# First up-projection weight load of the MLP stage moved into the output-mixing stage: buffer placement, semaphore lifetime and load ordering

A Trainium2 kernel in raw Bass, reviewed for correctness before it was run.

## The reference

~~~python
import math
import jax, jax.numpy as jnp
from jax import lax
import numpy as np
D_MODEL = 1024
BATCH = 1
SEQ = 2048
DEPTH = 1
HEAD_DIM = 64
FOX_HEADS = 8
FOX_WIDTH = FOX_HEADS * HEAD_DIM
DIFF_HEADS = 4
DIFF_V_DIM = 2 * HEAD_DIM
DIFF_WIDTH = DIFF_HEADS * DIFF_V_DIM
DIFF_QK_WIDTH = DIFF_HEADS * 2 * HEAD_DIM
MIX_WIDTH = FOX_WIDTH + DIFF_WIDTH
D_FF = 4 * D_MODEL
Q_BLOCK = 128
RMS_EPS = 1e-6
FORGET_BIAS_INIT = 3.0
LAMBDA_INIT_STD = 0.1
IN_SPLITS = (FOX_WIDTH, FOX_WIDTH, FOX_WIDTH, FOX_HEADS, DIFF_QK_WIDTH, DIFF_QK_WIDTH, DIFF_WIDTH)
IN_COLS = sum(IN_SPLITS)
kernel_name = "hybrid_fox_diffattn_block"
def rmsnorm(x, g):
    xf = x.astype(jnp.float32)
    y = xf * lax.rsqrt(jnp.mean(xf * xf, axis=-1, keepdims=True) + RMS_EPS)
    return (y * g.astype(jnp.float32)).astype(x.dtype)
def lambda_init_fn(layer_idx):
    return 0.8 - 0.6 * math.exp(-0.3 * layer_idx)
def alibi_slopes(n_heads):
    return jnp.asarray(2.0 ** (-8.0 * np.arange(1, n_heads + 1) / n_heads), dtype=jnp.float32)
def sweep_query_blocks(step, seq):
    n_blocks = seq // Q_BLOCK
    out = lax.map(step, jnp.arange(n_blocks))
    out = jnp.moveaxis(out, 0, 1)
    return out.reshape(out.shape[0], seq, out.shape[-1])
def causal_positions(i, seq):
    q_pos = i * Q_BLOCK + jnp.arange(Q_BLOCK)
    k_pos = jnp.arange(seq)
    return q_pos, k_pos, k_pos[None, :] <= q_pos[:, None]
def forgetting_attention(q, k, v, f_logit):
    B, S, H, Dh = q.shape
    scale = Dh ** -0.5
    c = jnp.cumsum(jax.nn.log_sigmoid(f_logit.astype(jnp.float32)), axis=1)
    c = jnp.transpose(c, (0, 2, 1))
    def step(i):
        start = i * Q_BLOCK
        q_i = lax.dynamic_slice_in_dim(q, start, Q_BLOCK, axis=1)
        c_i = lax.dynamic_slice_in_dim(c, start, Q_BLOCK, axis=2)
        _, _, mask = causal_positions(i, S)
        s = jnp.einsum('bqhd,bkhd->bhqk', q_i, k).astype(jnp.float32) * scale
        s = s + c_i[..., :, None] - c[..., None, :]
        s = jnp.where(mask, s, -jnp.inf)
        p = jax.nn.softmax(s, axis=-1)
        o = jnp.einsum('bhqk,bkhd->bqhd', p.astype(v.dtype), v)
        return o.reshape(B, Q_BLOCK, H * Dh)
    return sweep_query_blocks(step, S)
def differential_attention(q, k, v, lam, g_sub, lam_init):
    B, S, H, _, Dh = q.shape
    Dv = v.shape[-1]
    scale = Dh ** -0.5
    slopes = alibi_slopes(H)
    def step(i):
        start = i * Q_BLOCK
        q_i = lax.dynamic_slice_in_dim(q, start, Q_BLOCK, axis=1)
        q_pos, k_pos, mask = causal_positions(i, S)
        dist = (q_pos[:, None] - k_pos[None, :]).astype(jnp.float32)
        bias = -slopes[:, None, None] * dist
        s = jnp.einsum('bqhnd,bkhnd->bhnqk', q_i, k).astype(jnp.float32) * scale
        s = s + bias[None, :, None]
        s = jnp.where(mask, s, -jnp.inf)
        p = jax.nn.softmax(s, axis=-1)
        a = p[:, :, 0] - lam * p[:, :, 1]
        o = jnp.einsum('bhqk,bkhd->bqhd', a.astype(v.dtype), v)
        o = rmsnorm(o, g_sub) * (1.0 - lam_init)
        return o.reshape(B, Q_BLOCK, H * Dv)
    return sweep_query_blocks(step, S)
def setup_inputs(seed: int = 0) -> dict:
    key = jax.random.key(seed)
    ks = jax.random.split(key, 16)
    f32 = jnp.float32
    def gain(k, n):
        return 1.0 + 0.02 * jax.random.normal(k, (DEPTH, n), f32)
    return {
        "x": jax.random.normal(ks[0], (BATCH, SEQ, D_MODEL), f32),
        "g_pre_mix": gain(ks[1], D_MODEL),
        "w_in": jax.random.normal(ks[2], (DEPTH, D_MODEL, IN_COLS), f32) * D_MODEL ** -0.5,
        "b_forget": FORGET_BIAS_INIT + 0.1 * jax.random.normal(ks[3], (DEPTH, FOX_HEADS), f32),
        "lambda_q1": LAMBDA_INIT_STD * jax.random.normal(ks[4], (DEPTH, HEAD_DIM), f32),
        "lambda_k1": LAMBDA_INIT_STD * jax.random.normal(ks[5], (DEPTH, HEAD_DIM), f32),
        "lambda_q2": LAMBDA_INIT_STD * jax.random.normal(ks[6], (DEPTH, HEAD_DIM), f32),
        "lambda_k2": LAMBDA_INIT_STD * jax.random.normal(ks[7], (DEPTH, HEAD_DIM), f32),
        "g_subln": gain(ks[8], DIFF_V_DIM),
        "w_out": jax.random.normal(ks[9], (DEPTH, MIX_WIDTH, D_MODEL), f32) * MIX_WIDTH ** -0.5,
        "g_post_mix": gain(ks[10], D_MODEL),
        "g_pre_mlp": gain(ks[11], D_MODEL),
        "w_up": jax.random.normal(ks[12], (DEPTH, D_MODEL, D_FF), f32) * D_MODEL ** -0.5,
        "w_down": jax.random.normal(ks[13], (DEPTH, D_FF, D_MODEL), f32) * D_FF ** -0.5,
        "g_post_mlp": gain(ks[14], D_MODEL),
    }
def reference(x, g_pre_mix, w_in, b_forget, lambda_q1, lambda_k1, lambda_q2, lambda_k2,
              g_subln, w_out, g_post_mix, g_pre_mlp, w_up, w_down, g_post_mlp):
    B, S, _ = x.shape
    split_idx = [int(v) for v in np.cumsum(IN_SPLITS)[:-1]]
    for l in range(DEPTH):
        h = rmsnorm(x, g_pre_mix[l])
        proj = jnp.einsum('bsd,dc->bsc', h, w_in[l])
        fq, fk, fv, f_logit, dq, dk, dv = jnp.split(proj, split_idx, axis=-1)
        f_logit = f_logit + b_forget[l]
        fox = forgetting_attention(
            fq.reshape(B, S, FOX_HEADS, HEAD_DIM),
            fk.reshape(B, S, FOX_HEADS, HEAD_DIM),
            fv.reshape(B, S, FOX_HEADS, HEAD_DIM),
            f_logit)
        lam_init = lambda_init_fn(l)
        lam = (jnp.exp(jnp.sum(lambda_q1[l].astype(jnp.float32) * lambda_k1[l].astype(jnp.float32)))
               - jnp.exp(jnp.sum(lambda_q2[l].astype(jnp.float32) * lambda_k2[l].astype(jnp.float32)))
               + lam_init)
        diff = differential_attention(
            dq.reshape(B, S, DIFF_HEADS, 2, HEAD_DIM),
            dk.reshape(B, S, DIFF_HEADS, 2, HEAD_DIM),
            dv.reshape(B, S, DIFF_HEADS, DIFF_V_DIM),
            lam, g_subln[l], lam_init)
        mix = jnp.einsum('bsc,cd->bsd', jnp.concatenate([fox, diff], axis=-1), w_out[l])
        x = x + rmsnorm(mix, g_post_mix[l])
        h = rmsnorm(x, g_pre_mlp[l])
        u = jnp.square(jax.nn.relu(jnp.einsum('bsd,df->bsf', h, w_up[l])))
        x = x + rmsnorm(jnp.einsum('bsf,fd->bsd', u, w_down[l]), g_post_mlp[l])
    return x
_drawn_inputs = setup_inputs
def setup_inputs(seed=0):
    import zlib
    import numpy as np
    out = dict(_drawn_inputs(seed))
    spreads = {}
    factors = {'b_forget': 23.312,
     'g_subln': 3.849,
     'g_post_mix': 10.567,
     'g_pre_mlp': 37.481,
     'g_post_mlp': 60.904}
    for name, (base, spread) in spreads.items():
        noise = np.random.default_rng([zlib.crc32(name.encode()), seed]).standard_normal(out[name].shape)
        drawn = base * np.exp(spread * noise) if base else spread * noise
        out[name] = __import__('jax').numpy.asarray(drawn.astype(out[name].dtype))
    for name, factor in factors.items():
        out[name] = (out[name] * factor).astype(out[name].dtype)
    return out
~~~

## The kernel before

This version passed the check below.

Parts that the change does not touch are left out, as marked.

~~~python
from collections import defaultdict, namedtuple
from contextlib import ExitStack
import concourse.bass as bass
from concourse import mybir
F32 = mybir.dt.float32
F32R = mybir.dt.float32r
ALU = mybir.AluOpType
ACT = mybir.ActivationFunctionType
AX = mybir.AxisListType
P = 128
D = 1024
S = 2048
KT = D // P
RT = S // P
HD = 64
DFF = 4 * D
EPS = 1e-6
FOX_HEADS = 8
DIFF_HEADS = 4
LAM_INIT = 0.2
LOGIT_COL = 3 * FOX_HEADS * HD
FOX, DIFF = 0, 1
ROOT = D ** -0.5
MASKED = -float(2 ** 100)
def f32(ap):
    return ap.bitcast(F32)
class Room:
    def __init__(self, nc, ctx, stage):
        self.nc, self.ctx, self.stage = nc, ctx, stage
    def sb(self, name, shape, dt=F32):
        return self.ctx.enter_context(self.nc.sbuf_tensor(f"{self.stage}_{name}", shape, dt))
    def ps(self, name, shape):
        return self.ctx.enter_context(self.nc.psum_tensor(f"{self.stage}_{name}", shape, F32))
    def sem(self, name):
        return self.ctx.enter_context(self.nc.semaphore(f"{self.stage}_{name}"))
Job = namedtuple("Job", "what n rb bank out")
def projection_jobs():
# ... lines 38 to 40 left out
    for c in range(2, 16):
# ... lines 42 to 45 left out
        if c % 8 == 7:
            names += [("val", c // 8, t) for t in range(RT)]
    jobs, outs = [], 0
    for m, (what, n, rb) in enumerate(names):
# ... lines 50 to 78 left out
class Lasting:
    def __init__(self, nc, ctx):
        with ExitStack() as first:
            r = Room(nc, first, "pj")
            self.out_sb = r.sb("out_sb", [P, 4, 1024], F32R)
            self.h_early = r.sb("h_early", [P, 2, KT, S // 2], F32R)
        with ExitStack() as second:
            r = Room(nc, second, "at")
            self.p_hi = r.sb("p_hi", [P, 4, 512], F32R)
            self.p_lo = r.sb("p_lo", [P, 4, 512], F32R)
# ... lines 89 to 91 left out
            self.k2 = r.sb("k2", [P, 6, 2, 512], F32R)
        with ExitStack() as third:
            r = Room(nc, third, "mo")
            self.g_post = r.sb("g_post", [P, D])
            self.g_pre = r.sb("g_pre", [P, D])
            self.w_lo_end = r.sb("w_lo_end", [P, 2, D], F32R)
            self.m_hi = r.sb("m_hi", [P, 2, KT, P], F32R)
            self.m_lo = r.sb("m_lo", [P, 2, KT, P], F32R)
            mo = {}
            for name, s in (("y", 0), ("y", 1), ("xin", 0), ("m_raw", 0), ("h_lo", 0), ("h_hi", 0),
                            ("xn", 0), ("xn", 1), ("xin", 1), ("m_raw", 1), ("h_lo", 1), ("h_hi", 1)):
                shape, dt = ([P, D] if name in ("y", "xin", "xn") else [P, KT, P]), F32R if name[0] == "h" else F32
                mo[name, s] = r.sb(f"{name}{s}", shape, dt)
            self.y, self.xin, self.xn, self.m_raw, self.h_hi, self.h_lo = (
                [mo[name, s] for s in range(2)] for name in ("y", "xin", "xn", "m_raw", "h_hi", "h_lo"))
            self.w_raw = [t[:, :] for t in self.y + self.xn] + \
                         [f32(t[:, :, :]).rearrange("p k r -> p (k r)") for t in self.h_hi + self.h_lo]
        r = Room(nc, ctx, "ml")
        self.xres = r.sb("xres", [P, 4, D])
        self.sums = r.sb("y", [P, KT, D])
        self.u_hi = r.sb("u_hi", [P, 2, 2, 1024], F32R)
        self.u_lo = r.sb("u_lo", [P, 2, 2, 1024], F32R)
        r = Room(nc, ctx, "at")
        self.ident_r = r.sb("ident_r", [P, P], F32R)
        self.mask_q = r.sb("mask_q", [P, P], F32R)
        self.mean = r.sb("mean", [P, 1])
        self.half_power = r.sb("half_power", [P, 4])
        self.inverse = r.sb("inverse", [P, 4])
        self.lam_s = r.sb("lam_s", [P, 4])
        self.nlam = r.sb("nlam", [P, 1])
        self.gsub = r.sb("gsub", [P, 1])
        self.stored = [r.sem(f"stored{s}") for s in range(4)]
        self.rows_stored = r.sem("rows_stored")
        self.q_loaded = [r.sem(f"q_loaded{n}") for n in range(2)]
        self.k_loaded = [r.sem(f"k_loaded{n}") for n in range(6)]
        self.o_stored = [r.sem(f"o_stored{s}") for s in range(ORING)]
        self.w_loaded = [r.sem(f"w_loaded{k}") for k in range(KT)]
        self.m_loaded = [r.sem(f"m_loaded{s}") for s in range(2)]
        self.x_loaded = [r.sem(f"x_loaded{s}") for s in range(2)]
    def wait_mixed(self, eng):
        for s in range(ORING):
            eng.wait_ge(self.o_stored[s], 16 * ((4 * 8 + ORING - 1 - s) // ORING))
def turned_tile(t):
    return (t + 4) % RT
def load_query(sp, b, keep, qk, q_rows):
    n, cols = b.qb % 2, slice(512 * b.J, 512 * b.J + 512)
    src = qk[(0 if b.kind == FOX else 8) + b.i, :, :, cols].rearrange("z (s r) n -> z r s n", s=2)
    sp.dma_start(f32(keep.q1[0:64, n]), src[0]).then_inc(keep.q_loaded[n], 16)
    sp.dma_start(f32(keep.q1[64:P, n]), src[1]).then_inc(keep.q_loaded[n], 16)
    sp.dma_start(f32(keep.q2[64:P, n]), src[0]).then_inc(keep.q_loaded[n], 16)
    if b.kind == FOX:
        sp.dma_start(f32(keep.q2[0:4, n]), q_rows[:, 2 * b.i:2 * b.i + 2, cols]).then_inc(keep.q_loaded[n], 16)
    else:
        for s in range(2):
            sp.dma_start(f32(keep.q2[0:4, n, s]), q_rows[:, FOX_HEADS + b.i, cols]).then_inc(keep.q_loaded[n], 16)
def load_keys(sp, u, p, n, keep, qk, k_rows):
    kind, i, cols = u % 2, u // 2, slice(512 * p, 512 * p + 512)
    src = qk[(4 if kind == FOX else 12) + i, :, :, cols].rearrange("z (s r) n -> z r s n", s=2)
    sp.dma_start(f32(keep.k1[0:64, n]), src[0]).then_inc(keep.k_loaded[n], 16)
    sp.dma_start(f32(keep.k1[64:P, n]), src[0]).then_inc(keep.k_loaded[n], 16)
    sp.dma_start(f32(keep.k2[64:P, n]), src[1]).then_inc(keep.k_loaded[n], 16)
    if kind == FOX:
        sp.dma_start(f32(keep.k2[0:4, n]), k_rows[:, 2 * i:2 * i + 2, cols]).then_inc(keep.k_loaded[n], 16)
    else:
        for s in range(2):
            sp.dma_start(f32(keep.k2[0:4, n, s]), k_rows[:, FOX_HEADS + i, cols]).then_inc(keep.k_loaded[n], 16)
def project(nc, keep, x, g_pre_mix, w_in, b_forget, lams, g_subln, qk, vals, q_rows, k_rows):
    H, D4 = FOX_HEADS, DIFF_HEADS
    SEGS = P // H
    SEG = S // SEGS
    XR = 3
    OR = 4
    logits = nc.dram_tensor("logits", [2, H, S], F32).ap()
# ... lines 165 to 179 left out
    carry_job = next(m for m, job in enumerate(jobs) if job.what == "carry")
    early_done = next(m for m, job in enumerate(jobs) if job.what == "val" and job.n == DIFF and job.rb == RT // 2 - 1)
    blocks = attention_blocks()
    early_queries = [next(b for b in blocks if b.qb == q) for q in range(2)]
# ... lines 184 to 192 left out
    with ExitStack() as ctx:
        r = Room(nc, ctx, "pj")
        ident = r.sb("ident", [P, P])
        ss = r.sb("ss", [P, RT])
        ms = r.sb("ms", [P, RT])
        rstd = r.sb("rstd", [P, RT])
        power = r.sb("power", [P, 1])
        eps = r.sb("eps", [P, 1])
# ... lines 201 to 205 left out
        acc = r.ps("acc", [P, 8, 512])
        with ExitStack() as early:
            e_room = Room(nc, early, "pje")
            xin = e_room.sb("xin", [P, XR, D])
            xn = e_room.sb("xn", [P, 2, D])
# ... lines 211 to 237 left out
        w_ready = r.sem("w_ready")
        multiplied = r.sem("multiplied")
        out_hi = r.sem("out_hi")
        evacuated = r.sem("evacuated")
# ... lines 242 to 253 left out
        ROWS = 16 * 16
        GATES = 13
# ... lines 256 to 281 left out
        def _(sp):
# ... lines 283 to 300 left out
            load_piece(1)
            for t in range(5, RT):
                load_x(t)
            load_piece(2)
# ... lines 305 to 318 left out
            sp.wait_ge(rows_stored, ROWS)
            sp.wait_ge(multiplied, early_done + 1)
            sp.wait_ge(cleared, 1)
            load_query(sp, early_queries[0], keep, qk, q_rows)
# ... lines 323 to 327 left out
        def _(pool):
# ... lines 329 to 356 left out
            split_lo(1)
            for t in range(5, RT):
                scale_row(t)
            for t in (keep.ident_r, keep.mask_q):
# ... lines 361 to 392 left out
            for piece in range(2, len(pieces)):
# ... lines 394 to 398 left out
                split_lo(piece)
            pool.wait_ge(multiplied, early_done + 1)
            pool.memset(f32(keep.q2[0:64, :, :, :]), 0.0).then_inc(cleared, 1)
            pool.memset(f32(keep.k2[0:64, :, :, :]), 0.0).then_inc(cleared, 1)
        @block.scalar
        def _(act):
# ... lines 405 to 411 left out
            def split_hi(z):
                what, n, _ = pieces[z]
                act.wait_ge(raw_loaded[z % 2], 16 * (z // 2 + 1))
                if what == "qk" and n >= 2:
                    act.wait_ge(multiplied, last_job["qk", n - 2] + 1)
                elif what == "val0":
                    act.wait_ge(rows_stored, ROWS)
                elif what == "val1":
                    act.wait_ge(multiplied, last_job["val", FOX] + 1)
                hi, _ = split_to(z)
                act.activation(hi, raw[:, z % 2], ACT.Copy).then_inc(w_hi_ready, 1)
# ... lines 423 to 439 left out
            for what, m, lo, hi in sequence:
                if what == "flip":
                    act.wait_ge(flipped, m + 1)
                    act.activation(held(0, m * P, P), pair(m), ACT.Copy).then_inc(h_hi_ready, 1)
                    if m + 3 < RT:
                        square(m + 3)
                    if m in (2, 3):
# ... lines 447 to 451 left out
                if job.out is not None:
                    if job.what != "logit":
                        act.wait_ge(multiplied, m + 1)
                        if job.out >= OR:
                            act.wait_ge(stored[job.out % OR], 16 * (job.out // OR))
# ... lines 457 to 474 left out
        def _(dve):
# ... lines 476 to 489 left out
            for what, m, lo, hi in sequence:
# ... lines 491 to 500 left out
                if job.what == "logit":
                    dve.wait_ge(multiplied, m + 1)
                    if job.out >= OR:
                        dve.wait_ge(stored[job.out % OR], 16 * (job.out // OR))
                    dve.tensor_copy(f32(out_sb[0:2 * H, job.out % OR, 0:512]), acc[0:2 * H, job.bank, :])\
                        .then_inc(evacuated, 1)
                elif job.what == "carry":
                    dve.wait_ge(multiplied, m + 1)
                    dve.tensor_copy(carry[:, :], acc[:, job.bank, 0:1]).then_inc(evacuated, 1)
                    dve.wait_ge(evacuated, m + 1)
# ... lines 511 to 559 left out
        def _(pe):
            pe.wait_ge(const_ready, 4)
            for what, m, lo, hi in sequence:
# ... lines 563 to 571 left out
                if lo == 0:
                    if before[m] is not None:
                        pe.wait_ge(evacuated, before[m] + 1)
                    elif m >= 12:
                        pe.wait_ge(h_ready, RT)
                if job.what == "logit":
                    h_hi, h_lo = (held(z, job.rb * 512, 512) for z in range(2))
# ... lines 579 to 604 left out
                if hi == KT:
                    last.then_inc(multiplied, 1)
PROB_COLUMNS = 141 * 128
PRING = 4
TRING = 3
SETS = 6
ORING = 3
SPREAD_LAG, VAR_LAG, POW_LAG = 2, 3, 5
DVE_TILES = (0,)
# ... lines 614 to 706 left out
RUSH = {"score": -0.98, "max": -0.24, "corr": 0.23, "exp": 0.27, "fix": -0.06, "chain": -0.22, "mix": 0.63,
        "turn": 0.04, "hi": 0.14, "lo": -0.12, "pv": 0.25}
SPREAD, LEAD, EARLY = 1.31, 0.45, 0.94
# ... lines 710 to 720 left out
def attention_steps(blocks, scores, turns):
# ... lines 722 to 853 left out
    return walk.order()
def attend(nc, keep, qk, vals, q_rows, k_rows, mixT, w_out, x):
    blocks = attention_blocks()
    scores = attention_scores(blocks)
# ... lines 858 to 893 left out
    with ExitStack() as ctx:
# ... lines 895 to 955 left out
        def _(sp):
            differential = False
            for what, arg in steps:
# ... lines 959 to 982 left out
                elif what == "store":
                    q, first = arg, pairs[arg][0]
                    sp.wait_ge(x_free, ring_at["spread", q] + 1)
                    sp.dma_start(mixT[first.i + (0 if first.kind == FOX else 4), :, 512 * first.J:512 * first.J + 512],
                                 o_sb[:, q % ORING, :]).then_inc(o_stored[q % ORING], 16)
                elif what == "fetch":
# ... lines 989 to 995 left out
                    else:
                        for s in range(ORING):
                            sp.wait_ge(o_stored[s], 16 * sum(1 for q in range(last_pair[1] + 1) if q % ORING == s))
                        sp.dma_start(keep.m_raw[n][:, :, :],
                                     mixT[:, :, bass.ts(turned_tile(n), P)].rearrange("k p n -> p k n"))\
                          .then_inc(keep.m_loaded[n], 16)
        @block.gpsimd
# ... lines 1003 to 1276 left out
                        last = pe.matmul(out, v[:, 0:P], p_lo[:, ring, t.off:512], start=False, stop=t.end)
                    last.then_inc(p_used, 1)
                elif what == "var":
                    at = ring_at["var", arg]
                    pe.wait_ge(o_squared, diff_no[arg.n] + 1)
                    pe.wait_ge(x_free, at - TRING + 1)
                    for a in range(4):
                        last = pe.matmul(ps_t[:, at % TRING, a:a + 1], o_sq[:, a * P:(a + 1) * P], keep.mean[:, :],
                                         start=True, stop=True)
                    last.then_inc(x_ready, 1)
                elif what == "spread":
                    q, at, first = arg, ring_at["spread", arg], pairs[arg][0]
                    if first.kind == FOX:
                        pe.wait_ge(summed, fox_no[pairs[q][1].n] + 1)
                    else:
                        pe.wait_ge(o_pow, diff_no[first.n] + 1)
                    pe.wait_ge(x_free, at - TRING + 1)
                    for a in range(4):
                        if first.kind == FOX:
                            factors = wide[:, q % 2, a].rearrange("p s r -> p (s r)")
                        else:
                            factors = row[:, q % 2, a:a + 1].to_broadcast([P, P])
                        last = pe.transpose(ps_t[:, at % TRING, a * P:(a + 1) * P], factors, ident)
                    last.then_inc(x_ready, 1)
def mix_out(nc, keep, mixT, x, g_post_mix, g_pre_mlp, x2, h2T, rows_hi, rows_lo):
    with ExitStack() as ctx:
        r = Room(nc, ctx, "mo")
        w_hi = r.sb("w_hi", [P, KT, D], F32R)
        w_lo_begin = r.sb("w_lo_begin", [P, KT - 2, D], F32R)
        w_lo = [w_lo_begin[:, k, :] for k in range(KT - 2)] + [keep.w_lo_end[:, n, :] for n in range(2)]
        w_raw, m_raw, m_hi, m_lo, xin = keep.w_raw, keep.m_raw, keep.m_hi, keep.m_lo, keep.xin
        y, xn, h_hi, h_lo, g_post, g_pre = keep.y, keep.xn, keep.h_hi, keep.h_lo, keep.g_post, keep.g_pre
        ident = f32(keep.ident_r[:, :])
        w_loaded, m_loaded, x_loaded = keep.w_loaded, keep.m_loaded, keep.x_loaded
        power = r.sb("power", [P, 1])
        eps = r.sb("eps", [P, 1])
        ss = r.sb("ss", [P, 2, RT])
        rstd = r.sb("rstd", [P, 2, RT])
        acc = r.ps("acc", [P, 2, D])
        flip = r.ps("flip", [P, 2, D])
        const_ready = r.sem("const_ready")
        gains_loaded = r.sem("gains_loaded")
        w_hi_ready = r.sem("w_hi_ready")
        w_ready = r.sem("w_ready")
        m_hi_ready = r.sem("m_hi_ready")
        m_ready = r.sem("m_ready")
        multiplied = r.sem("multiplied")
        ss_ready = r.sem("ss_ready")
        rstd_step = r.sem("rstd_step")
        y_step = r.sem("y_step")
        xn_ready = r.sem("xn_ready")
        flipped = r.sem("flipped")
        h_hi_ready = r.sem("h_hi_ready")
        h_ready = r.sem("h_ready")
        x2_stored = [r.sem(f"x2_stored{s}") for s in range(2)]
        h_stored = [r.sem(f"h_stored{s}") for s in range(2)]
        block = ctx.enter_context(nc.Block())
        LAST = RT // 2
        def kept(t, s, slots, rows, resident):
            return rows[:, :, bass.ts(t - LAST, P)] if resident else slots[s][:, :, :]
        @block.sync
        def _(sp):
            sp.dma_start(g_post[:, :], g_post_mix[0:1, :].to_broadcast([P, D])).then_inc(gains_loaded, 16)
            sp.dma_start(g_pre[:, :], g_pre_mlp[0:1, :].to_broadcast([P, D])).then_inc(gains_loaded, 16)
            keep.wait_mixed(sp)
            for lo, hi, shift in ((0, LAST - 3, 4), (LAST - 3, LAST - 1, 4 - RT)):
                with sp.Fori(lo, hi) as i:
                    for s in range(2):
                        t = 2 * i + s + 2
                        sp.wait_ge(m_ready, t + 1)
                        sp.dma_start(m_raw[s][:, :, :], mixT[:, :, bass.ts(t + shift, P)].rearrange("k p n -> p k n"))\
                          .then_inc(m_loaded[s], 16)
                        sp.wait_ge(y_step, 2 * (t - 1))
                        sp.dma_start(xin[s][:, :], x[0, bass.ts(t + shift, P), :]).then_inc(x_loaded[s], 16)
        @block.gpsimd
        def _(pool):
            pool.memset(power[:, :], -0.5).then_inc(const_ready, 1)
            pool.memset(eps[:, :], EPS).then_inc(const_ready, 1)
            pool.wait_ge(const_ready, 2)
            with pool.Fori(0, RT) as t:
                for n in range(2):
                    pool.wait_ge(ss_ready, 2 * t + n + 1)
                    pool.tensor_tensor(ss[:, n, bass.ds(t, 1)], ss[:, n, bass.ds(t, 1)], eps[:, :], ALU.add)\
                        .then_inc(rstd_step, 1)
                    pool.wait_ge(rstd_step, 4 * t + 2 * n + 1)
                    pool.tensor_tensor(rstd[:, n, bass.ds(t, 1)], ss[:, n, bass.ds(t, 1)], power[:, :],
                                       ALU.pow).then_inc(rstd_step, 1)
        @block.scalar
        def _(act):
            for s in range(2):
                act.sem_inc(x2_stored[s], 16)
                act.sem_inc(h_stored[s], 32)
            def tile(i, s, t):
                act.wait_ge(multiplied, t + 3)
                act.wait_ge(xn_ready, t + 1)
                act.wait_ge(flipped, t + 1)
                act.activation(xn[s][:, :], acc[:, s, :], ACT.Square, scale=ROOT, accum_out=ss[:, 0, bass.ds(t, 1)])\
                   .then_inc(ss_ready, 1)
                act.wait_ge(y_step, 2 * t + 2)
                act.activation(xn[s][:, :], y[s][:, :], ACT.Square, scale=ROOT, accum_out=ss[:, 1, bass.ds(t, 1)])\
                   .then_inc(ss_ready, 1)
                act.dma_start(x2[bass.ts(t, P), :], y[s][:, :]).then_inc(x2_stored[s], 16)
            def keep_hi(i, s, t, resident):
                act.wait_ge(flipped, t + 3)
                if not resident:
                    act.wait_ge(h_stored[s], 32 * (i + 1))
                act.activation(kept(t, s, h_hi, rows_hi, resident),
                               flip[:, s, :].rearrange("p (k r) -> p k r", r=P), ACT.Copy).then_inc(h_hi_ready, 1)
                if not resident:
                    act.wait_ge(h_ready, t + 3)
                    for n, src in enumerate((h_hi, h_lo)):
                        act.dma_start(h2T[n, :, :, bass.ts(t, P)].rearrange("k p n -> p k n"), f32(src[s][:, :, :]))\
                           .then_inc(h_stored[s], 16)
            act.sem_inc(flipped, 2)
# ... lines 1391 to 1395 left out
            for lo, hi, resident in ((0, LAST // 2, False), (LAST // 2, LAST - 1, True)):
                with act.Fori(lo, hi) as i:
                    tile(i, 1, 2 * i + 1)
                    keep_hi(i, 0, 2 * i, resident)
                    tile(i + 1, 0, 2 * i + 2)
                    keep_hi(i, 1, 2 * i + 1, resident)
            tile(LAST - 1, 1, RT - 1)
            keep_hi(LAST - 1, 0, RT - 2, True)
            keep_hi(LAST - 1, 1, RT - 1, True)
            for s in range(2):
                act.wait_ge(x2_stored[s], 16 * (LAST + 1))
                act.wait_ge(h_stored[s], 32 * (LAST // 2 + 1))
        @block.vector
        def _(dve):
# ... lines 1410 to 1412 left out
            def split_mix(i, s, t):
                dve.wait_ge(m_loaded[s], 16 * (i + 1))
                dve.wait_ge(multiplied, t + 1)
                dve.tensor_copy(m_hi[:, s], m_raw[s][:, :, :]).then_inc(m_hi_ready, 1)
                dve.wait_ge(m_hi_ready, t + 1)
# ... lines 1418 to 1430 left out
            def keep_lo(s, t, resident):
                dve.wait_ge(h_hi_ready, t + 1)
                dve.tensor_tensor(kept(t, s, h_lo, rows_lo, resident),
                                  flip[:, s, :].rearrange("p (k r) -> p k r", r=P),
                                  f32(kept(t, s, h_hi, rows_hi, resident)), ALU.subtract).then_inc(h_ready, 1)
            split_mix(0, 0, 0)
            for k in range(KT):
# ... lines 1438 to 1444 left out
            for lo, hi, resident in ((0, LAST // 2, False), (LAST // 2, LAST - 1, True)):
                with dve.Fori(lo, hi) as i:
                    split_mix(i + 1, 0, 2 * i + 2)
                    norms(i, 1, 2 * i + 1)
# ... lines 1449 to 1453 left out
                    pre_norm(i + 1, 0, 2 * i + 2)
            norms(LAST - 1, 1, RT - 1)
            keep_lo(0, RT - 2, True)
            pre_norm(LAST - 1, 1, RT - 1)
            keep_lo(1, RT - 1, True)
        @block.tensor
        def _(pe):
            pe.sem_inc(multiplied, 2)
            def multiply_first():
                pe.wait_ge(m_ready, 3)
                for k in range(KT):
                    pe.wait_ge(w_ready, k + 1)
                    for n, (lhs, rhs) in enumerate(((m_hi, w_hi[:, k, :]), (m_hi, w_lo[k]), (m_lo, w_hi[:, k, :]))):
                        for b in range(D // 512):
                            cols = slice(b * 512, (b + 1) * 512)
                            last = pe.matmul(acc[:, 0, cols], lhs[:, 0, k], rhs[:, cols],
                                             start=(k == 0 and n == 0),
                                             stop=(k == KT - 1 and n == 2))
                last.then_inc(multiplied, 1)
            def multiply(i, s, t):
                pe.wait_ge(m_ready, t + 3)
                if not isinstance(t, int) or t > 1:
                    pe.wait_ge(y_step, 2 * t - 3)
                for b in range(D // 512):
                    cols = slice(b * 512, (b + 1) * 512)
                    for k in range(KT):
                        pe.matmul(acc[:, s, cols], m_hi[:, s, k], w_hi[:, k, cols], start=(k == 0), stop=False)
                        pe.matmul(acc[:, s, cols], m_hi[:, s, k], w_lo[k][:, cols], start=False, stop=False)
                        last = pe.matmul(acc[:, s, cols], m_lo[:, s, k], w_hi[:, k, cols],
                                         start=False, stop=(k == KT - 1))
                last.then_inc(multiplied, 1)
            def transpose(s, t):
                pe.wait_ge(xn_ready, t + 3)
                pe.wait_ge(h_ready, t + 1)
                for k in range(KT):
                    last = pe.transpose(flip[:, s, k * P:(k + 1) * P], xn[s][:, k * P:(k + 1) * P], ident)
                last.then_inc(flipped, 1)
            multiply_first()
            multiply(0, 1, 1)
            transpose(0, 0)
            with pe.Fori(0, LAST - 1) as i:
                multiply(i, 0, 2 * i + 2)
                transpose(1, 2 * i + 1)
                multiply(i, 1, 2 * i + 3)
                transpose(0, 2 * i + 2)
            transpose(1, RT - 1)
def mlp(nc, keep, h_hi, h_lo, h2T, w_up, w_down, x2, g_post_mlp, out):
    SW = S // 2
    ST = SW // P
    FC = 256
    FT = FC // P
    NC = DFF // FC
    RB = SW // 512
    UB = FT * RB
    YB = ST * D // 512
    XS = 4
    with ExitStack() as ctx:
        r = Room(nc, ctx, "ml")
        y, u_hi, u_lo, xres = keep.sums, keep.u_hi, keep.u_lo, keep.xres
        up_raw = r.sb("up_raw", [P, KT, FC])
        up_hi = r.sb("up_hi", [P, KT, FC], F32R)
        up_lo = r.sb("up_lo", [P, KT, FC], F32R)
        dn_raw = r.sb("dn_raw", [P, FT, D])
        dn_hi = r.sb("dn_hi", [P, FT, D], F32R)
        dn_lo = r.sb("dn_lo", [P, FT, D], F32R)
        relu = r.sb("relu", [P, 2, 512])
        gain = r.sb("gain", [P, D])
        junk = r.sb("junk", [P, D])
        power = r.sb("power", [P, 1])
        ss = r.sb("ss", [P, 2 * ST])
        rstd = r.sb("rstd", [P, 2 * ST])
        ps_u = r.ps("ps_u", [P, 4, 512])
        ps_y = r.ps("ps_y", [P, 4, 512])
        const_ready = r.sem("const_ready")
        gain_loaded = r.sem("gain_loaded")
        h_loaded = [r.sem(f"h_loaded{rb}") for rb in range(RB)]
        up_loaded = r.sem("up_loaded")
        dn_loaded = r.sem("dn_loaded")
        up_hi_ready = r.sem("up_hi_ready")
        up_lo_ready = r.sem("up_lo_ready")
        dn_hi_ready = r.sem("dn_hi_ready")
        dn_lo_ready = r.sem("dn_lo_ready")
        up_done = r.sem("up_done")
        dn_done = r.sem("dn_done")
        relued = r.sem("relued")
        u_step = r.sem("u_step")
        y_added = r.sem("y_added")
        y_cleared = r.sem("y_cleared")
        ss_ready = r.sem("ss_ready")
        rstd_step = r.sem("rstd_step")
        x_loaded = [r.sem(f"x_loaded{s}") for s in range(XS)]
        y_normed = r.sem("y_normed")
        out_ready = r.sem("out_ready")
        last_ready = r.sem("last_ready")
        stored = [r.sem(f"stored{s}") for s in range(XS)]
        block = ctx.enter_context(nc.Block())
        up_v = w_up.rearrange("o (k p) f -> p (o k) f", p=P)
        dn_v = w_down.rearrange("o (k p) d -> p (o k) d", p=P)
        by_half = [(t, half) for half in range(2) for t in range(ST)]
        by_tile = [(t, half) for half in range(2) for t in range(ST // 2)] + \
                  [(t, half) for t in range(ST // 2, ST) for half in range(2)]
        def sweeps(eng, up, down):
            up(0, 0, 0)
            for w in range(2):
                with eng.Fori(0, NC // 2 - 1) as i:
                    up(w, 2 * i + 1, 1)
                    down(w, 2 * i, 0)
# ... lines 1561 to 1576 left out
        def _(sp):
            def load_up(n, c):
                sp.wait_ge(up_lo_ready, FT * (n + 1))
                sp.dma_start(up_raw[:, :, :], up_v[:, :, bass.ds(c * FC, FC)]).then_inc(up_loaded, 16)
            def load_h():
                for rb in range(RB):
                    rows = slice(rb * 512, (rb + 1) * 512)
                    for z, dst in enumerate((h_hi, h_lo)):
                        for k in range(0, KT, 2):
                            sp.dma_start(f32(dst[:, k:k + 2, rows]),
                                         h2T[z, k:k + 2, :, rows].rearrange("k p n -> p k n"))\
                              .then_inc(h_loaded[rb], 16)
            def load_x(n):
                if n >= XS:
                    sp.wait_ge(stored[n % XS], 16 * (n // XS))
                sp.dma_start(xres[:, n % XS, :], x2[row(n):row(n) + P, :]).then_inc(x_loaded[n % XS], 16)
            def store(n):
                if n % ST == ST - 1:
                    sp.wait_ge(last_ready, n // ST + 1)
                else:
                    sp.wait_ge(out_ready, n - n // ST + 1)
                at = turned_tile(row(n) // P) * P
                sp.dma_start(out[0, at:at + P, :], xres[:, n % XS, :]).then_inc(stored[n % XS], 16)
            def up(w, c, s):
                n = w * NC + c
                if not final(c) and not (first(c) and w):
                    load_up(n + 1, c + 1)
            def down(w, c, s):
                n = w * NC + c
                sp.wait_ge(dn_lo_ready, 2 * n + 2)
                sp.dma_start(dn_raw[:, :, :], dn_v[:, bass.ds(c * FT, FT), :]).then_inc(dn_loaded, 16)
                if final(c):
                    for t in range(XS - 1):
                        load_x(w * ST + t)
                    if w == 0:
                        load_up(NC, 0)
                        sp.wait_ge(up_done, UB + UB * NC)
                        load_h()
                        load_up(NC + 1, 1)
                    for t in range(ST):
                        if t + XS - 1 < ST:
                            load_x(w * ST + t + XS - 1)
                        store(w * ST + t)
            load_up(0, 0)
            sp.dma_start(gain[:, :], g_post_mlp[0:1, :].to_broadcast([P, D])).then_inc(gain_loaded, 16)
            sweeps(sp, up, down)
            for s in range(XS):
                sp.wait_ge(stored[s], 16 * (2 * ST // XS))
        @block.gpsimd
        def _(pool):
            pool.sem_inc(up_lo_ready, FT)
            pool.sem_inc(dn_lo_ready, 2)
            pool.memset(power[:, :], -0.5).then_inc(const_ready, 1)
            def lo_up(n):
                for f in range(FT):
                    cols = slice(f * P, (f + 1) * P)
                    pool.wait_ge(up_hi_ready, FT * n + f + 1)
                    pool.tensor_tensor(up_lo[:, :, cols], up_raw[:, :, cols], f32(up_hi[:, :, cols]),
                                       ALU.subtract).then_inc(up_lo_ready, 1)
            def lo_down(n):
                for half in range(2):
                    cols = slice(half * 512, (half + 1) * 512)
                    pool.wait_ge(dn_hi_ready, 2 * n + half + 1)
                    pool.tensor_tensor(dn_lo[:, :, cols], dn_raw[:, :, cols], f32(dn_hi[:, :, cols]),
                                       ALU.subtract).then_inc(dn_lo_ready, 1)
            def up(w, c, s):
                n = w * NC + c
                if first(c):
# ... lines 1645 to 1683 left out
        def _(act):
            act.sem_inc(relued, 4)
            def hi_up(n, f, early=False):
                cols = slice(f * P, (f + 1) * P)
                act.wait_ge(up_loaded, 16 * (n + 1))
                if early:
                    act.wait_ge(up_done, UB * n + RB * (f + 1))
                else:
                    act.wait_ge(up_done, UB * (n + 1))
                act.activation(up_hi[:, :, cols], up_raw[:, :, cols], ACT.Copy).then_inc(up_hi_ready, 1)
            def hi_down(n, early):
                act.wait_ge(dn_loaded, 16 * (n + 1))
                for half in range(2):
                    cols = slice(half * 512, (half + 1) * 512)
                    if early and half == 0:
                        act.wait_ge(dn_done, YB * (n + 1) + ST)
                    elif early or half == 0:
                        act.wait_ge(dn_done, YB * (n + 2))
                    act.activation(dn_hi[:, :, cols], dn_raw[:, :, cols], ACT.Copy).then_inc(dn_hi_ready, 1)
            def up(w, c, s):
# ... lines 1704 to 1706 left out
                for b in range(UB):
# ... lines 1708 to 1711 left out
                    if first(c) and b % RB == RB - 1:
                        hi_up(n + 1, b // RB, early=True)
            def down(w, c, s):
                n = w * NC + c
# ... lines 1716 to 1820 left out
                                  start=(f == 0), stop=False)
                        pe.matmul(ps_y[:, b % 4, :], u_hi[:, s, f, rows], dn_lo[:, f, cols],
                                  start=False, stop=False)
                        last = pe.matmul(ps_y[:, b % 4, :], u_lo[:, s, f, rows], dn_hi[:, f, cols],
                                         start=False, stop=(f == FT - 1))
                    last.then_inc(dn_done, 1)
            sweeps(pe, up, down)
def hybrid_block(nc, x, g_pre_mix, w_in, b_forget, lambda_q1, lambda_k1, lambda_q2, lambda_k2,
                 g_subln, w_out, g_post_mix, g_pre_mlp, w_up, w_down, g_post_mlp, out):
    qk = nc.dram_tensor("qk", [16, 2, P, S], F32).ap()
    vals = nc.dram_tensor("vals", [2, 4, S, 256], F32).ap()
    q_rows = nc.dram_tensor("q_rows", [4, FOX_HEADS + DIFF_HEADS, S], F32).ap()
    k_rows = nc.dram_tensor("k_rows", [4, FOX_HEADS + DIFF_HEADS, S], F32).ap()
    mixT = nc.dram_tensor("mixT", [KT, P, S], F32).ap()
    x2 = nc.dram_tensor("x2", [S, D], F32).ap()
    h2T = nc.dram_tensor("h2T", [2, KT, P, S // 2], F32).ap()
    with ExitStack() as ctx:
        keep = Lasting(nc, ctx)
        project(nc, keep, x, g_pre_mix, w_in, b_forget, (lambda_q1, lambda_k1, lambda_q2, lambda_k2), g_subln,
                qk, vals, q_rows, k_rows)
        attend(nc, keep, qk, vals, q_rows, k_rows, mixT, w_out, x)
        r = Room(nc, ctx, "h2")
        rows_hi = r.sb("rows_hi", [P, KT, S // 2], F32R)
        rows_lo = r.sb("rows_lo", [P, KT, S // 2], F32R)
        mix_out(nc, keep, mixT, x, g_post_mix, g_pre_mlp, x2, h2T, rows_hi, rows_lo)
        mlp(nc, keep, rows_hi, rows_lo, h2T, w_up, w_down, x2, g_post_mlp, out)
_INS = ["x", "g_pre_mix", "w_in", "b_forget", "lambda_q1", "lambda_k1", "lambda_q2", "lambda_k2",
        "g_subln", "w_out", "g_post_mix", "g_pre_mlp", "w_up", "w_down", "g_post_mlp"]
def kernel(**inputs):
    import numpy as _np
    import concourse.bacc as _bacc
    from concourse import mybir as _mybir
    from concourse.bass_utils import run_bass_kernel_spmd as _run
    nc = _bacc.Bacc("TRN2", target_bir_lowering=False, num_devices=1)
    arrays, args = {}, []
    for name in _INS:
        a = _np.ascontiguousarray(inputs[name])
        arrays[f"in_{name}_dram"] = a
        args.append(nc.dram_tensor(f"in_{name}_dram", a.shape, _mybir.dt.from_np(a.dtype), kind="ExternalInput").ap())
    args.append(nc.dram_tensor("out_0_dram", (1, S, D), _mybir.dt.float32, kind="ExternalOutput").ap())
    hybrid_block(nc, *args)
    r = _run(nc, [arrays], core_ids=[0])
    return r.results[0]["out_0_dram"]
~~~

## The change

The MLP stage used to begin by fetching its first chunk of `w_up`, so its first split and matmul waited out a DMA. The change issues that fetch at the end of `mix_out`'s sync stream, once the last mix matmul has finished with the weight buffer, so the transfer overlaps the remaining norms and transposes. The destination is placed at the address where `mlp` will allocate its own `up_raw`. `up_loaded` moves into `Lasting` so that its count carries across the two blocks.

~~~diff
--- before.py
+++ after.py
@@ -127,8 +127,9 @@
         self.o_stored = [r.sem(f"o_stored{s}") for s in range(ORING)]
         self.w_loaded = [r.sem(f"w_loaded{k}") for k in range(KT)]
         self.m_loaded = [r.sem(f"m_loaded{s}") for s in range(2)]
         self.x_loaded = [r.sem(f"x_loaded{s}") for s in range(2)]
+        self.up_loaded = r.sem("up_loaded")
     def wait_mixed(self, eng):
         for s in range(ORING):
             eng.wait_ge(self.o_stored[s], 16 * ((4 * 8 + ORING - 1 - s) // ORING))
 def turned_tile(t):
@@ -1297,9 +1298,9 @@
                         else:
                             factors = row[:, q % 2, a:a + 1].to_broadcast([P, P])
                         last = pe.transpose(ps_t[:, at % TRING, a * P:(a + 1) * P], factors, ident)
                     last.then_inc(x_ready, 1)
-def mix_out(nc, keep, mixT, x, g_post_mix, g_pre_mlp, x2, h2T, rows_hi, rows_lo):
+def mix_out(nc, keep, mixT, x, g_post_mix, g_pre_mlp, x2, h2T, rows_hi, rows_lo, w_up, up_raw):
     with ExitStack() as ctx:
         r = Room(nc, ctx, "mo")
         w_hi = r.sb("w_hi", [P, KT, D], F32R)
         w_lo_begin = r.sb("w_lo_begin", [P, KT - 2, D], F32R)
@@ -1347,8 +1348,11 @@
                         sp.dma_start(m_raw[s][:, :, :], mixT[:, :, bass.ts(t + shift, P)].rearrange("k p n -> p k n"))\
                           .then_inc(m_loaded[s], 16)
                         sp.wait_ge(y_step, 2 * (t - 1))
                         sp.dma_start(xin[s][:, :], x[0, bass.ts(t + shift, P), :]).then_inc(x_loaded[s], 16)
+            sp.wait_ge(multiplied, RT + 2)
+            sp.dma_start(up_raw[:, :, :], w_up.rearrange("o (k p) f -> p (o k) f", p=P)[:, :, 0:256])\
+              .then_inc(keep.up_loaded, 16)
         @block.gpsimd
         def _(pool):
             pool.memset(power[:, :], -0.5).then_inc(const_ready, 1)
             pool.memset(eps[:, :], EPS).then_inc(const_ready, 1)
@@ -1508,10 +1512,10 @@
     YB = ST * D // 512
     XS = 4
     with ExitStack() as ctx:
         r = Room(nc, ctx, "ml")
+        up_raw = r.sb("up_raw", [P, KT, FC])
         y, u_hi, u_lo, xres = keep.sums, keep.u_hi, keep.u_lo, keep.xres
-        up_raw = r.sb("up_raw", [P, KT, FC])
         up_hi = r.sb("up_hi", [P, KT, FC], F32R)
         up_lo = r.sb("up_lo", [P, KT, FC], F32R)
         dn_raw = r.sb("dn_raw", [P, FT, D])
         dn_hi = r.sb("dn_hi", [P, FT, D], F32R)
@@ -1526,9 +1530,9 @@
         ps_y = r.ps("ps_y", [P, 4, 512])
         const_ready = r.sem("const_ready")
         gain_loaded = r.sem("gain_loaded")
         h_loaded = [r.sem(f"h_loaded{rb}") for rb in range(RB)]
-        up_loaded = r.sem("up_loaded")
+        up_loaded = keep.up_loaded
         dn_loaded = r.sem("dn_loaded")
         up_hi_ready = r.sem("up_hi_ready")
         up_lo_ready = r.sem("up_lo_ready")
         dn_hi_ready = r.sem("dn_hi_ready")
@@ -1616,9 +1620,8 @@
                     for t in range(ST):
                         if t + XS - 1 < ST:
                             load_x(w * ST + t + XS - 1)
                         store(w * ST + t)
-            load_up(0, 0)
             sp.dma_start(gain[:, :], g_post_mlp[0:1, :].to_broadcast([P, D])).then_inc(gain_loaded, 16)
             sweeps(sp, up, down)
             for s in range(XS):
                 sp.wait_ge(stored[s], 16 * (2 * ST // XS))
@@ -1841,9 +1844,11 @@
         attend(nc, keep, qk, vals, q_rows, k_rows, mixT, w_out, x)
         r = Room(nc, ctx, "h2")
         rows_hi = r.sb("rows_hi", [P, KT, S // 2], F32R)
         rows_lo = r.sb("rows_lo", [P, KT, S // 2], F32R)
-        mix_out(nc, keep, mixT, x, g_post_mix, g_pre_mlp, x2, h2T, rows_hi, rows_lo)
+        with ExitStack() as early:
+            up_raw = Room(nc, early, "mo").sb("up_raw", [P, KT, 256])
+        mix_out(nc, keep, mixT, x, g_post_mix, g_pre_mlp, x2, h2T, rows_hi, rows_lo, w_up, up_raw)
         mlp(nc, keep, rows_hi, rows_lo, h2T, w_up, w_down, x2, g_post_mlp, out)
 _INS = ["x", "g_pre_mix", "w_in", "b_forget", "lambda_q1", "lambda_k1", "lambda_q2", "lambda_k2",
         "g_subln", "w_out", "g_post_mix", "g_pre_mlp", "w_up", "w_down", "g_post_mlp"]
 def kernel(**inputs):
~~~

## The check

The check is the build for the chip, then a run in the instruction-level simulator with its race detector on. The run must end, and the outputs must be finite and agree with the reference within bounds. The ways it can end:

A. it passes
B. a data race: two accesses to the same memory (SBUF, PSUM or DRAM) that nothing orders, a PSUM bank conflict among them
C. a semaphore race: a wait that different increments can meet, or an increment or clear that is not ordered with a wait and can change what the wait sees
D. deadlock or hang: instructions wait on each other for ever, whether the build finds the cycle, the simulator stops, or the run times out
E. NaN or inf turns up in an output or on the way
F. wrong values: finite, but they differ from the reference by more than the check allows
G. a read of memory that was never written or still holds another tile's data, or an access out of bounds
H. the build refuses the kernel: no space, an operand or instruction that the hardware rules do not allow, or a check of the builder such as low-precision accumulation
I. the chip stops the program with an error

## The review, before the run

**Address of the early buffer (least trusted).** The prefetch writes through handle `mo_up_raw`, and `mlp` reads through a different handle, `ml_up_raw`. The two must have the same address.
- The early tensor is allocated when only `Lasting`, `rows_hi` and `rows_lo` are live, then released.
- `mix_out` allocates and releases everything through its own `ExitStack`, so `mlp` starts from the same allocator state.
- `mlp`'s first `r.sb` call is `up_raw = r.sb("up_raw", [P, KT, FC])`, with FC = 256 and the same shape. `keep.sums`, `keep.u_hi` and the other `keep` buffers are not allocated there.
- Both handles therefore land just after `rows_lo`.
- Using a handle after its scope closes is already the pattern in `Lasting`.

**What the early buffer overlaps in `mix_out`.** The first allocation there is `w_hi`, 8·1024·4 = 32 KiB per partition. `up_raw` is 8 KiB, so it covers exactly `w_hi[:, 0:2, :]`. `w_lo_begin`, the gains and the `y`/`xn` slots are untouched.

**Write after read on `w_hi`.** The last readers are PE's matmuls.
- `multiplied` receives 2 from `pe.sem_inc(multiplied, 2)`, 1 from `multiply_first`, 1 from `multiply(0, 1, 1)`, and 2·7 from `Fori(0, LAST - 1)`. The total is 18.
- `sp.wait_ge(multiplied, RT + 2)` asks for 18, so it needs every increment. Only PE increments it, so no other combination can satisfy the wait.
- The 18th increment is on the final matmul of tile 15. Matmuls complete in program order, as the Trainium skill's TensorE page says, so no `w_hi` read is left. Only transposes remain, and they read `xn` and `ident`.
- Earlier writers and splitters of `w_hi` are ordered through `pe.wait_ge(w_ready, k + 1)` before those matmuls.

**Older traffic in that region from `attend`.** `keep.wait_mixed(sp)` precedes the new DMA in the same stream, so the `o_sb` stores have landed. The block boundary covers the engines.

**Deadlock.** The new wait is the last thing on SP in `mix_out`, after all `m_raw` and `xin` loads. PE needs nothing later from SP. ACT already waits for the same value through `multiplied, t + 3` at t = 15.

**`up_loaded` counts.** The prefetch gives 16, and `hi_up(0, …)` waits for `16 * (n + 1)` = 16. Removing `load_up(0, 0)` keeps the total unchanged.
- The next load, `load_up(1, 1)`, waits for `up_lo_ready` ≥ 2·FT = 4. That is Pool's initial 2 plus the two increments of `lo_up(0)`.
- `lo_up(0)` waits on `up_hi_ready`, which follows ACT's wait on `up_loaded`. Load 1 therefore cannot overwrite load 0 or add to the semaphore while it is in flight.
- The removed wait in `load_up(0, 0)` was satisfied by the initial `sem_inc` alone, so nothing depended on it.

**DMA in flight across the block boundary.** SP does not wait for completion in `mix_out`. The semaphore belongs to `Lasting`, so it is neither released nor reused. `m_loaded` already carries a count from `attend` into `mix_out` in the same way. No `mlp` tensor other than `up_raw` occupies those bytes.

**Readers in `mlp`.** ACT's `hi_up` waits on `up_loaded`, and Pool's `lo_up` is behind `up_hi_ready`. The read does not rely on the block barrier.

**Source slice and dtype.** The rearrange is the one `up_v` uses, and `0:256` equals `ds(0, FC)`. Source and destination are both F32, with shape [128, 8, 256].

**Space and names.** Peak SBUF is unchanged, since the early tensor is released before `w_hi` is allocated. One extra semaphore stays live through three stages, and `mlp` creates one fewer. `mo_up_raw` and `ml_up_raw` are distinct names.

**Numerics.** The arithmetic is unchanged.

Chances: A 92%, B 3%, C 1%, D 1%, E 0.5%, F 0.5%, G 1%, H 1%, I 0%.

Forecast: A

## The result

The version read memory that it had not written, or went out of bounds.

~~~text
RuntimeError: Attempt to read data for sbuf tensor ml_up_raw (id: 105) accessed memory that's potentially conflicting with
  - mo_up_raw (line 31, 
~~~

## The repair

A later version passed the same check. Against the failing version:

~~~diff
--- before.py
+++ after.py
@@ -101,19 +101,20 @@
             for name, s in (("y", 0), ("y", 1), ("xin", 0), ("m_raw", 0), ("h_lo", 0), ("h_hi", 0),
                             ("xn", 0), ("xn", 1), ("xin", 1), ("m_raw", 1), ("h_lo", 1), ("h_hi", 1)):
                 shape, dt = ([P, D] if name in ("y", "xin", "xn") else [P, KT, P]), F32R if name[0] == "h" else F32
                 mo[name, s] = r.sb(f"{name}{s}", shape, dt)
             self.y, self.xin, self.xn, self.m_raw, self.h_hi, self.h_lo = (
                 [mo[name, s] for s in range(2)] for name in ("y", "xin", "xn", "m_raw", "h_hi", "h_lo"))
             self.w_raw = [t[:, :] for t in self.y + self.xn] + \
                          [f32(t[:, :, :]).rearrange("p k r -> p (k r)") for t in self.h_hi + self.h_lo]
         r = Room(nc, ctx, "ml")
-        self.xres = r.sb("xres", [P, 4, D])
+        self.dn_raw = r.sb("dn_raw", [P, 2, D])
+        self.up_raw = r.sb("up_raw", [P, KT, 256])
         self.sums = r.sb("y", [P, KT, D])
         self.u_hi = r.sb("u_hi", [P, 2, 2, 1024], F32R)
         self.u_lo = r.sb("u_lo", [P, 2, 2, 1024], F32R)
         r = Room(nc, ctx, "at")
         self.ident_r = r.sb("ident_r", [P, P], F32R)
         self.mask_q = r.sb("mask_q", [P, P], F32R)
         self.mean = r.sb("mean", [P, 1])
         self.half_power = r.sb("half_power", [P, 4])
         self.inverse = r.sb("inverse", [P, 4])
@@ -1293,19 +1294,19 @@
                         pe.wait_ge(o_pow, diff_no[first.n] + 1)
                     pe.wait_ge(x_free, at - TRING + 1)
                     for a in range(4):
                         if first.kind == FOX:
                             factors = wide[:, q % 2, a].rearrange("p s r -> p (s r)")
                         else:
                             factors = row[:, q % 2, a:a + 1].to_broadcast([P, P])
                         last = pe.transpose(ps_t[:, at % TRING, a * P:(a + 1) * P], factors, ident)
                     last.then_inc(x_ready, 1)
-def mix_out(nc, keep, mixT, x, g_post_mix, g_pre_mlp, x2, h2T, rows_hi, rows_lo, w_up, up_raw):
+def mix_out(nc, keep, mixT, x, g_post_mix, g_pre_mlp, x2, h2T, rows_hi, rows_lo, w_up):
     with ExitStack() as ctx:
         r = Room(nc, ctx, "mo")
         w_hi = r.sb("w_hi", [P, KT, D], F32R)
         w_lo_begin = r.sb("w_lo_begin", [P, KT - 2, D], F32R)
         w_lo = [w_lo_begin[:, k, :] for k in range(KT - 2)] + [keep.w_lo_end[:, n, :] for n in range(2)]
         w_raw, m_raw, m_hi, m_lo, xin = keep.w_raw, keep.m_raw, keep.m_hi, keep.m_lo, keep.xin
         y, xn, h_hi, h_lo, g_post, g_pre = keep.y, keep.xn, keep.h_hi, keep.h_lo, keep.g_post, keep.g_pre
         ident = f32(keep.ident_r[:, :])
         w_loaded, m_loaded, x_loaded = keep.w_loaded, keep.m_loaded, keep.x_loaded
@@ -1344,19 +1345,19 @@
                 with sp.Fori(lo, hi) as i:
                     for s in range(2):
                         t = 2 * i + s + 2
                         sp.wait_ge(m_ready, t + 1)
                         sp.dma_start(m_raw[s][:, :, :], mixT[:, :, bass.ts(t + shift, P)].rearrange("k p n -> p k n"))\
                           .then_inc(m_loaded[s], 16)
                         sp.wait_ge(y_step, 2 * (t - 1))
                         sp.dma_start(xin[s][:, :], x[0, bass.ts(t + shift, P), :]).then_inc(x_loaded[s], 16)
             sp.wait_ge(multiplied, RT + 2)
-            sp.dma_start(up_raw[:, :, :], w_up.rearrange("o (k p) f -> p (o k) f", p=P)[:, :, 0:256])\
+            sp.dma_start(keep.up_raw[:, :, :], w_up.rearrange("o (k p) f -> p (o k) f", p=P)[:, :, 0:256])\
               .then_inc(keep.up_loaded, 16)
         @block.gpsimd
         def _(pool):
             pool.memset(power[:, :], -0.5).then_inc(const_ready, 1)
             pool.memset(eps[:, :], EPS).then_inc(const_ready, 1)
             pool.wait_ge(const_ready, 2)
             with pool.Fori(0, RT) as t:
                 for n in range(2):
                     pool.wait_ge(ss_ready, 2 * t + n + 1)
@@ -1507,27 +1508,26 @@
     FC = 256
     FT = FC // P
     NC = DFF // FC
     RB = SW // 512
     UB = FT * RB
     YB = ST * D // 512
     XS = 4
     with ExitStack() as ctx:
         r = Room(nc, ctx, "ml")
-        up_raw = r.sb("up_raw", [P, KT, FC])
-        y, u_hi, u_lo, xres = keep.sums, keep.u_hi, keep.u_lo, keep.xres
+        y, u_hi, u_lo, up_raw, dn_raw = keep.sums, keep.u_hi, keep.u_lo, keep.up_raw, keep.dn_raw
         up_hi = r.sb("up_hi", [P, KT, FC], F32R)
         up_lo = r.sb("up_lo", [P, KT, FC], F32R)
-        dn_raw = r.sb("dn_raw", [P, FT, D])
         dn_hi = r.sb("dn_hi", [P, FT, D], F32R)
         dn_lo = r.sb("dn_lo", [P, FT, D], F32R)
         relu = r.sb("relu", [P, 2, 512])
         gain = r.sb("gain", [P, D])
+        xres = r.sb("xres", [P, XS, D])
         junk = r.sb("junk", [P, D])
         power = r.sb("power", [P, 1])
         ss = r.sb("ss", [P, 2 * ST])
         rstd = r.sb("rstd", [P, 2 * ST])
         ps_u = r.ps("ps_u", [P, 4, 512])
         ps_y = r.ps("ps_y", [P, 4, 512])
         const_ready = r.sem("const_ready")
         gain_loaded = r.sem("gain_loaded")
         h_loaded = [r.sem(f"h_loaded{rb}") for rb in range(RB)]
@@ -1839,21 +1839,19 @@
     h2T = nc.dram_tensor("h2T", [2, KT, P, S // 2], F32).ap()
     with ExitStack() as ctx:
         keep = Lasting(nc, ctx)
         project(nc, keep, x, g_pre_mix, w_in, b_forget, (lambda_q1, lambda_k1, lambda_q2, lambda_k2), g_subln,
                 qk, vals, q_rows, k_rows)
         attend(nc, keep, qk, vals, q_rows, k_rows, mixT, w_out, x)
         r = Room(nc, ctx, "h2")
         rows_hi = r.sb("rows_hi", [P, KT, S // 2], F32R)
         rows_lo = r.sb("rows_lo", [P, KT, S // 2], F32R)
-        with ExitStack() as early:
-            up_raw = Room(nc, early, "mo").sb("up_raw", [P, KT, 256])
-        mix_out(nc, keep, mixT, x, g_post_mix, g_pre_mlp, x2, h2T, rows_hi, rows_lo, w_up, up_raw)
+        mix_out(nc, keep, mixT, x, g_post_mix, g_pre_mlp, x2, h2T, rows_hi, rows_lo, w_up)
         mlp(nc, keep, rows_hi, rows_lo, h2T, w_up, w_down, x2, g_post_mlp, out)
 _INS = ["x", "g_pre_mix", "w_in", "b_forget", "lambda_q1", "lambda_k1", "lambda_q2", "lambda_k2",
         "g_subln", "w_out", "g_post_mix", "g_pre_mlp", "w_up", "w_down", "g_post_mlp"]
 def kernel(**inputs):
     import numpy as _np
     import concourse.bacc as _bacc
     from concourse import mybir as _mybir
     from concourse.bass_utils import run_bass_kernel_spmd as _run
     nc = _bacc.Bacc("TRN2", target_bir_lowering=False, num_devices=1)
~~~

## Which parts matter

Each of these was run through the same check:

- only the part of the repair at lines 110 to 110 (from `self.xres = r.sb("xres", [P, 4, D])`) of the failing version: was refused by the build ("ValueError: Tensor name 'ml_up_raw' already used (TensorDebugInfo(tensor_name='ml_up_raw', format='NHC', shape=VecI64([128, 8, 256]))) /   line 1867, in kernel: hybrid_block(nc, *args) /   line 1852, in hybrid_block: mlp(nc, keep, rows_hi, rows_lo, h2T, w_up, w_down, x2, g_post_mlp, out)")
- only the part of the repair at lines 1525 to 1525 (from `junk = r.sb("junk", [P, D])`) of the failing version: was refused by the build ("ValueError: Tensor name 'ml_xres' already used (TensorDebugInfo(tensor_name='ml_xres', format='NHC', shape=VecI64([128, 4, 1024]))) /   line 1867, in kernel: hybrid_block(nc, *args) /   line 1852, in hybrid_block: mlp(nc, keep, rows_hi, rows_lo, h2T, w_up, w_down, x2, g_post_mlp, out)")
- the repair without its part at lines 1516 to 1520 (from `up_raw = r.sb("up_raw", [P, KT, FC])`) of the failing version: was refused by the build ("ValueError: Tensor name 'ml_up_raw' already used (TensorDebugInfo(tensor_name='ml_up_raw', format='NHC', shape=VecI64([128, 8, 256]))) /   line 1866, in kernel: hybrid_block(nc, *args) /   line 1851, in hybrid_block: mlp(nc, keep, rows_hi, rows_lo, h2T, w_up, w_down, x2, g_post_mlp, out)")

## Why

**The fault.** The first `w_up` chunk is written through one tensor and read through another. The two tensors share bytes, but to the simulator they are not the same tensor.

The write handle is made in `hybrid_block` by `up_raw = Room(nc, early, "mo").sb("up_raw", [P, KT, 256])`. Its name is `mo_up_raw`, and its scope closes before `mix_out` runs. The read handle is made in `mlp` by `up_raw = r.sb("up_raw", [P, KT, FC])` and is named `ml_up_raw`. The code reuses the region on purpose: both tensors are the first allocation after `rows_lo`, and each takes 8·256·4 bytes = 8 KiB per partition.

**Order of events.**
1. SP in `mix_out` passes `sp.wait_ge(multiplied, RT + 2)` and issues `sp.dma_start(up_raw[:, :, :], ...)`. The destination is `mo_up_raw`.
2. The DMA adds 16 to `keep.up_loaded`.
3. In `mlp`, `load_up(0, 0)` has been deleted, so nothing writes `ml_up_raw` for chunk 0.
4. By the code shown, the first reader is ACT's `hi_up` for n = 0. It waits for `up_loaded` to reach 16·(0 + 1) = 16, which the DMA supplied, and then reads `up_raw[:, :, cols]`, which is `ml_up_raw`. Pool's `lo_up(0)` comes later, behind `up_hi_ready`.
5. The simulator refuses the read: "Attempt to read data for sbuf tensor ml_up_raw (id: 105) accessed memory that's potentially conflicting with - mo_up_raw (line 31,". Line 31 is the allocation inside `Room.sb`.

The waits and counts are met. What is missing is any write through the tensor being read. In the version before, `load_up(0, 0)` wrote `ml_up_raw` itself, so each reader found data put there through its own handle.

**What removes it.** Three edits act together:
- `self.up_raw = r.sb("up_raw", [P, KT, 256])` in `Lasting`;
- the DMA destination changed to `keep.up_raw`;
- `up_raw` taken from `keep` in `mlp` instead of being allocated there.

Writer and reader then use one live tensor. That is a cure, and it also removes the dependence on two allocations happening to coincide. Dropping the `early` block and the extra parameter of `mix_out` follows from it.

**The other lines.** `dn_raw` moves into `Lasting` and `xres` moves into `mlp`. In `Lasting`, 8 KiB of `dn_raw` and 8 KiB of `up_raw` replace 16 KiB of `xres`. In `mlp` the same 16 KiB go the other way, so the totals are unchanged.

The order also fits. If allocations follow one another, `dn_raw` covers `g_post` and `g_pre` (4 + 4 KiB), and `up_raw` covers exactly `w_lo_end` (8 KiB). The matmuls are the last readers of `w_lo_end`, so the wait on `multiplied` still guards the early DMA. With `up_raw` first it would land on the two gains, which that wait does not cover (not run).

**What the partial runs show.** All three were refused by the build because a tensor name was "already used": twice `ml_up_raw`, once `ml_xres`. The new `Lasting` allocation and the removal of `mlp`'s own must therefore go together, and so must the two `xres` edits. None of these runs reached the simulator, so they do not say which part alone cures the refused read.

**Not settled.** The message is cut off, so it may list more tensors, and it does not name the reading instruction. Whether the swap of `xres` and `dn_raw` was needed for space was not run.

## On a chip

Probably harmless on a chip: by the order of allocation both handles have the same address, and the waits on `multiplied` and `up_loaded` order the matmuls, the DMA and the read. The Trainium skill's SBUF page describes an operand as a start address with steps and counts, so a tensor's name does not reach the engine. No chip run is shown, and the result would go wrong if another allocation in `mlp` came before `up_raw`.

## The review in hindsight

The review picked the right place, "The prefetch writes through handle `mo_up_raw`, and `mlp` reads through a different handle", and then closed it on the address and a precedent. It gave G 1%.

The step that went wrong is the use made of "Using a handle after its scope closes is already the pattern in `Lasting`." The sentence is true, but the precedent does not match. In the code shown, `Lasting` hands out a single handle, such as `keep.m_raw`, and both the loads and the readers go through it. There the read follows a write through the same tensor. The change is different: it writes one tensor and reads another.

The review assumed without checking that equal bytes were enough for the simulator. A search for the write that feeds `hi_up` at n = 0 would have shown the gap. `load_up(0, 0)` is deleted, and the next write through `ml_up_raw` is `load_up(1, 1)`, which itself waits for `lo_up(0)`. No write to `ml_up_raw` precedes its first read.

The analysis of the `multiplied` and `up_loaded` counts is not contradicted by the result.

## What to carry to other kernels

When a load is hoisted into an earlier stage, follow the handle as well as the address: for the simulator to accept an SBUF read like ACT's in `hi_up` here, the tensor that the DMA writes must be the tensor that the later engine reads. In the code shown, tensors on the same bytes passed where each was written through its own handle before being read, and the version that read through another handle was refused. If data must cross a scope, allocate one tensor that outlives both stages, remove the local allocation of the same name, and check again which old buffer the new placement covers and which wait protects it.
